# A change to a kernel

A Trainium2 kernel in raw Bass. Each change is traced through the code before it is run; then its result is given, and at the end why.

## The inputs

From the reference program:

~~~python
D_MODEL = 1024
BATCH = 1
SEQ = 1024
DEPTH = 2
DEC_BATCH = 8
DEC_SEQ = 8
PAST_LEN = 1024
PAGE_SIZE = 128
RWKV_HEAD = 64
RWKV_HEADS = D_MODEL // RWKV_HEAD
DECAY_LORA = 64
ICL_LORA = 64
GN_EPS = 64e-5
ATT_HEAD_DIM = 64
ATT_HEADS = D_MODEL // ATT_HEAD_DIM
ATT_KV_HEADS = 4
ATT_GROUP = ATT_HEADS // ATT_KV_HEADS
WINDOW = 128
BLOCK = WINDOW
ATT_SCALE = ATT_HEAD_DIM ** -0.5
NEG = -1e30
N_A = (DEPTH + 1) // 2
N_B = DEPTH // 2
ALPHA = (2 * DEPTH) ** 0.25
BETA = (8 * DEPTH) ** -0.25
LN_EPS = 1e-5
kernel_name = 'rwkv7_swa_sink_alibi_deepnorm_step'
_drawn_inputs = setup_inputs
def setup_inputs(seed: int = 0) -> dict:
    key = jax.random.key(seed)
    ks = jax.random.split(key, 26)
    f32 = jnp.float32
    D, H, N = D_MODEL, RWKV_HEADS, RWKV_HEAD
    HQ, HKV = ATT_HEADS * ATT_HEAD_DIM, ATT_KV_HEADS * ATT_HEAD_DIM
    wb = min(WINDOW, PAST_LEN)
    nrm = lambda k, shape, s: s * jax.random.normal(k, shape, f32)
    att_cols = jnp.concatenate([jnp.ones((HQ + HKV,), f32), jnp.full((HKV,), BETA, f32), jnp.ones((HQ,), f32)])
    return {
        'x_prompt': nrm(ks[0], (BATCH, SEQ, D), 1.0),
        'x_sample': nrm(ks[1], (DEC_BATCH, DEC_SEQ, D), 1.0),
        'state_wkv': nrm(ks[2], (N_A, DEC_BATCH, H, N, N), 0.3),
        'state_shift': nrm(ks[3], (N_A, DEC_BATCH, D), 1.0),
        'cache_win_k': nrm(ks[4], (N_B, DEC_BATCH, wb, ATT_KV_HEADS, ATT_HEAD_DIM), 1.0),
        'cache_win_v': nrm(ks[5], (N_B, DEC_BATCH, wb, ATT_KV_HEADS, ATT_HEAD_DIM), 1.0),
        'ln_g': 1.0 + nrm(ks[6], (DEPTH, D), 0.05),
        'ln_b': nrm(ks[7], (DEPTH, D), 0.02),
        'rwkv_mu': jax.random.uniform(ks[8], (N_A, 6, D), f32),
        'rwkv_w_in': nrm(ks[9], (N_A, 4, D, D), D ** -0.5) * jnp.array([1.0, 1.0, BETA, 1.0], f32)[None, :, None, None],
        'rwkv_w0': jax.random.uniform(ks[10], (N_A, D), f32, -6.0, 1.0),
        'rwkv_w1': nrm(ks[11], (N_A, D, DECAY_LORA), D ** -0.5),
        'rwkv_w2': nrm(ks[12], (N_A, DECAY_LORA, D), 0.5 * DECAY_LORA ** -0.5),
        'rwkv_a0': nrm(ks[13], (N_A, D), 0.3),
        'rwkv_a1': nrm(ks[14], (N_A, D, ICL_LORA), D ** -0.5),
        'rwkv_a2': nrm(ks[15], (N_A, ICL_LORA, D), 0.5 * ICL_LORA ** -0.5),
        'rwkv_k_k': 0.85 + nrm(ks[16], (N_A, D), 0.05),
        'rwkv_k_a': 1.0 + nrm(ks[17], (N_A, D), 0.05),
        'rwkv_r_k': nrm(ks[18], (N_A, H, N), 0.1),
        'rwkv_gn_g': 1.0 + nrm(ks[19], (N_A, D), 0.05),
        'rwkv_gn_b': nrm(ks[20], (N_A, D), 0.02),
        'rwkv_w_out': nrm(ks[21], (N_A, D, D), BETA * D ** -0.5),
        'att_w_in': nrm(ks[22], (N_B, D, 2 * HQ + 2 * HKV), D ** -0.5) * att_cols,
        'att_sinks': nrm(ks[23], (N_B, ATT_HEADS), 1.0),
        'att_w_out': nrm(ks[24], (N_B, HQ, D), BETA * HQ ** -0.5),
    }
def setup_inputs(seed=0):
    import zlib
    import numpy as np
    out = dict(_drawn_inputs(seed))
    spreads = {}
    factors = {'rwkv_r_k': 3.05, 'rwkv_gn_g': 6.909, 'rwkv_gn_b': 26.897, 'att_sinks': 63.059}
    for name, (base, spread) in spreads.items():
        noise = np.random.default_rng([zlib.crc32(name.encode()), seed]).standard_normal(out[name].shape)
        drawn = base * np.exp(spread * noise) if base else spread * noise
        out[name] = __import__('jax').numpy.asarray(drawn.astype(out[name].dtype))
    for name, factor in factors.items():
        out[name] = (out[name] * factor).astype(out[name].dtype)
    return out
~~~

## The kernel

This version passes the check below. Parts that the changes do not touch are left out, as marked.

~~~python
from contextlib import ExitStack
import numpy as np
import concourse.bass as bass
from concourse import mybir
F32 = mybir.dt.float32
F32R = mybir.dt.float32r
ALU = mybir.AluOpType
ACT = mybir.ActivationFunctionType
AX = mybir.AxisListType.X
D = 1024
DT = D // 128
SEQ, NB, NT = 1024, 8, 8
N = SEQ + NB * NT
TILES = SEQ // 128
H, HD = 16, 64
C = 64
KVH, G = 4, 4
WIN = 128
DECAY = -float(np.exp(-0.5))
ALPHA = 4.0 ** 0.25
SCALE = HD ** -0.5
LN_EPS, GN_EPS = 1e-5, 64e-5
PARTS = ((0, 364), (364, 364), (728, 360))
# ... lines 24 to 26 left out
class Tensors:
    def __init__(self, nc, stage, group=None):
        self.nc, self.stage, self.stack, self.sems = nc, stage, ExitStack(), []
        self.group = group
    def __enter__(self):
        return self
    def __exit__(self, *e):
        if self.group is not None:
            self.group.sems += self.sems
        elif self.sems:
            self.nc.clear_and_free_semaphores(self.sems)
            self.nc.all_engine_barrier()
        self.stack.close()
    def sb(self, name, *shape, dtype=F32):
        return self.stack.enter_context(self.nc.sbuf_tensor(f"{self.stage}_{name}", list(shape), dtype))
    def ps(self, name, *shape):
        return self.stack.enter_context(self.nc.psum_tensor(f"{self.stage}_{name}", list(shape), F32))
    def sem(self, name):
        self.sems.append(self.nc.alloc_semaphore(f"{self.stage}_{name}"))
        return self.sems[-1]
# ... lines 47 to 53 left out
def mixed_projections(nc, group, a, scr, keep, outp):
    with Tensors(nc, "mix", group) as m:
        mu, rest_mu, w0, a0 = m.sb("mu", 128, 6, DT), m.sb("rest_mu", 128, 6, DT), m.sb("w0", 128, DT), m.sb("a0", 128, DT)
        k_k, k_a, r_k = m.sb("k_k", 128, DT), m.sb("k_a", 128, DT), m.sb("r_k", 128, DT)
        headsum, headpick, ident, tiny = m.sb("headsum", 128, 128), m.sb("headpick", 128, 2), m.sb("ident", 128, 128), m.sb("tiny", 128, 1)
        lora2 = m.sb("lora2", 128, 2, 2, 128)
        wt, out = m.sb("wt", 128, 2, DT, 128), m.sb("out", 128, 2, N)
        w_high, w_low = (m.sb(x, 128, 2, DT, 128, dtype=F32R) for x in ("w_high", "w_low"))
        high, low = (m.sb(x, 128, DT, N, dtype=F32R) for x in ("high", "low"))
# ... lines 63 to 72 left out
        acc = m.ps("acc", 128, 2, 3, 512)
# ... lines 74 to 76 left out
        w_loaded, l_loaded, r_stored, g_stored, v_stored = ([m.sem(f"{x}{s}") for s in range(2)] for x in (
            "w_loaded", "l_loaded", "r_stored", "g_stored", "v_stored"))
        scaled, mixed, rounded, split, freed = (m.sem(x) for x in ("scaled", "mixed", "rounded", "split", "freed"))
        w_rounded, w_copied, w_split, acc_made, evacuated = (m.sem(x) for x in ("w_rounded", "w_copied", "w_split", "acc_made", "evacuated"))
        v_turned, v_kept, hid_acc, hid_made = (m.sem(x) for x in ("v_turned", "v_kept", "hid_acc", "hid_made"))
# ... lines 82 to 85 left out
        vec, bonused, dotted, dots_kept = (m.sem(x) for x in ("vec", "bonused", "dotted", "dots_kept"))
        r_loaded, early_stored, late_stored, reset_loaded, shift_copied = (m.sem(x) for x in (
            "r_loaded", "early_stored", "late_stored", "reset_loaded", "shift_copied"))
        V, R, K, G_ = range(4)
        JOBS = 4 * DT
# ... lines 91 to 94 left out
        VEC = 8
# ... lines 96 to 189 left out
            def _(pool):
                for j in range(DT):
                    pool.wait_ge(decayed, 3 * j + 1)
                    prompt, sample = both(decay[:, j % 2, 1])
                    pool.memset(prompt.rearrange("p (c t) -> p c t", t=C)[:, :, 0:1], 1.0).then_inc(ones_set, 1)
                    pool.memset(sample[:, :, 0:1], 1.0).then_inc(ones_set, 1)
# ... lines 196 to 576 left out
def store_tiles(eng, dram, j, row, stored):
    tiles = dram.shape[2]
    eng.dma_start(dram[0:TILES].rearrange("t p j n -> p t j n")[:, :, j, :],
                  row[:, 0:SEQ].rearrange("p (t n) -> p t n", t=TILES)).then_inc(stored, 16)
    eng.dma_start(dram[TILES, :, j, 0:NB * NT], row[:, SEQ:N]).then_inc(stored, 16)
def delta_rule(nc, group, a, scr, keep, outp, ahead):
    with Tensors(nc, "delta", group) as m:
        kr, bk = m.sb("kr", 128, 4, 2, DT, 64), m.sb("bk", 128, 2, 2, DT, 64)
        grams = m.sb("grams", 128, 3, DT, 4, 64)
        v_rows = m.sb("v_rows", 128, 3, DT, 64)
# ... lines 587 to 596 left out
        gate, gated = m.sb("gate", 128, 2, DT, 64), m.sb("gated", 128, 2, DT, 64)
# ... lines 598 to 600 left out
        block_ones, ident, unit64 = m.sb("block_ones", 128, 128), m.sb("ident", 128, 128), m.sb("unit64", 128, 64)
# ... lines 602 to 610 left out
        consts_loaded, zeroed = m.sem("consts_loaded"), m.sem("zeroed")
# ... lines 612 to 622 left out
        bonus_made, y_made, normed, y_squared, y_rooted, y_turned, y_gated = (m.sem(x) for x in (
            "bonus_made", "y_made", "normed", "y_squared", "y_rooted", "y_turned", "y_gated"))
# ... lines 625 to 628 left out
        NORM, SOLVE = 7, 15
# ... lines 630 to 1147 left out
def three_passes(pe, out, w_high, w_low, r_high, r_low, columns):
    for d in range(DT):
        for k, (w, r) in enumerate(((w_high, r_high), (w_high, r_low), (w_low, r_high))):
            mm = pe.matmul(out, w[:, d, :], r[:, d, columns], start=d == 0 and k == 0, stop=d == DT - 1 and k == 2)
    return mm
HALF = D // 2
ROW_TILES = TILES + 1
# ... lines 1155 to 1158 left out
def project_and_norm(nc, group, a, stage, weights, layer, x, parts, w, w_raw, w_raw_loaded, lines, y_tiles, x_rows, o, store, follow):
    with Tensors(nc, stage, group) as m:
        high, low = parts
        work, gain, shift, ident = lines["work"], lines["gain"], lines["shift"], lines["ident"]
        sums, less_mean, squares, root, scale = (m.sb(x, 128, ROW_TILES) for x in ("sums", "less_mean", "squares", "root", "scale"))
        eps = m.sb("eps", 128, 1)
        acc = [m.ps(f"acc{k}", 128, 512) for k in range(4)]
        turn = [m.ps(f"turn{k}", 128, 512) for k in range(4)]
# ... lines 1167 to 1169 left out
        w_high, w_low, r_high, r_low = (m.sem(x) for x in ("w_high", "w_low", "r_high", "r_low"))
        acc_made, added, summed, centred, squared, rooted, inverted, gained, normed = (m.sem(x) for x in (
            "acc_made", "added", "summed", "centred", "squared", "rooted", "inverted", "gained", "normed"))
        turned, high_kept, low_kept, stored = (m.sem(x) for x in ("turned", "high_kept", "low_kept", "stored"))
        with nc.Block() as block:
            @block.sync
            def _(sp):
# ... lines 1177 to 1181 left out
                def load_x(k):
                    half, part = k // 3, k % 3
# ... lines 1184 to 1206 left out
                if follow is not None:
                    sp.wait_ge(acc_made, ROW_TILES)
                    follow["load_first"](sp)
                    sp.wait_ge(acc_made, 2 * ROW_TILES)
                    sp.wait_ge(normed, ROW_TILES)
                    follow["sync"](sp)
                if store is not None:
                    for t in range(ROW_TILES):
                        sp.wait_ge(normed, t + 1)
                        store(sp, t, stored)
                    sp.wait_ge(stored, 16 * ROW_TILES)
# ... lines 1218 to 1223 stand in the diff
                    n = ROW_TILES * half + t
                    if half == 0:
                        pe.wait_ge(r_high, t + 1)
                    if n >= 4:
                        pe.wait_ge(added, n - 3)
                    for k, (part, weight) in enumerate(((high, 0), (low, 0), (high, 1))):
                        if half == 0 and k == 1:
                            pe.wait_ge(r_low, t + 1)
# ... lines 1232 to 1255 left out
                if follow is not None:
                    banks = (acc[2], acc[0], acc[1]), (acc[3], turn[2], turn[3])
                    def between(k):
                        if k < 2:
                            turn_rows(TILES - 1 + k)
# ... lines 1261 to 1267 stand in the diff
                    act.wait_ge(w_raw_loaded, 16 * (half + 1))
                    for d in tiles:
                        act.activation(w[half][0][:, d, :], w_raw[:, d, :], ACT.Copy).then_inc(w_high, 1)
                def round_tokens(t):
                    if y_tiles is not None:
                        act.wait_ge(y_loaded[t % 2], 16 * (t // 2 + 1))
                        n = 128 if t < TILES else NB * NT
# ... lines 1275 to 1306 left out
                act.wait_ge(r_low, ROW_TILES)
                act.wait_ge(eps_set, 1)
                for t in range(ROW_TILES):
                    sum_row(t)
                    if follow is not None and t >= 2:
                        keep_high(t - 2)
                    square_row(t)
# ... lines 1314 to 1320 stand in the diff
                    for d in tiles:
                        dve.wait_ge(w_high, DT * half + d + 1)
                        dve.tensor_tensor(w[half][1][:, d, :], w_raw[:, d, :], w[half][0][:, d, :].bitcast(F32), ALU.subtract).then_inc(w_low, 1)
                def rest_of_tokens(t):
                    dve.wait_ge(r_high, t + 1)
                    if y_tiles is not None:
                        n = 128 if t < TILES else NB * NT
# ... lines 1328 to 1369 left out
                for t in range(ROW_TILES):
                    add_rows(1, t)
                    centre_row(t)
                    if follow is not None and t >= 2:
                        keep_low(t - 2)
                    scale_row(t)
                    if follow is not None and t in (4, 6):
                        follow["split_first"](dve, t // 2 - 2)
# ... lines 1378 to 1392 stand in the diff
            sp.dma_start(wt[:, s], a["w_att"][s]).then_inc(w_loaded[s], 16)
# ... lines 1394 to 1403 stand in the diff
        dve.tensor_copy(w_high[:, s], wt[:, s]).then_inc(w_rounded, 1)
        dve.wait_ge(w_rounded, job + s + 1)
# ... lines 1406 to 1456 stand in the diff
        pv = m.ps("pv", 128, 2, 512)
        loaded = [m.sem(f"loaded{i}") for i in range(2)]
        keys_loaded = [m.sem(f"keys_loaded{i}") for i in range(2)]
        gate_loaded = [m.sem(f"gate_loaded{i}") for i in range(2)]
        v_turned, v_kept = m.sem("v_turned"), m.sem("v_kept")
# ... lines 1462 to 1468 stand in the diff
            return 128 * len(blocks(t))
        PLACE = (0, 1, 2, 3, 1, 2, 3, 1)
        with nc.Block() as block:
            @block.sync
            def _(sp):
                def load_keys(block, place, done):
                    for e in range(2):
                        for h in range(2):
                            dst = keys[64 * h:64 * h + 64, :, 128 * place:128 * place + 128].rearrange("p (i e) k -> p i e k", e=2)
                            sp.dma_start(dst[:, :, e, :], scr["ak"][block, 64 * e:64 * e + 64, :, :]).then_inc(done, 16)
                for t in range(TILES):
                    slot = t % 2
                    if t >= 2:
                        sp.wait_ge(scored, 4 * (t - 1))
                        sp.wait_ge(v_turned, t - 1)
                    sp.dma_start(q_in[:, slot], scr["aq"][t]).then_inc(loaded[slot], 16)
                    if t and PLACE[t] <= PLACE[t - 1]:
                        load_keys(t - 1, PLACE[t] - 1, keys_loaded[t % 2])
                    load_keys(t, PLACE[t], keys_loaded[t % 2])
                    sp.dma_start(v_in[:, slot], scr["av"][t]).then_inc(loaded[slot], 16)
                    if t >= 2:
# ... lines 1490 to 1511 stand in the diff
                def turn_probs(b, g):
                    pe.wait_ge(normed, 16 * b + 4 * g + 4)
                    if b or g:
                        pe.wait_ge(p_kept, 4 * b + g)
                    if g == 0:
                        pe.wait_ge(v_kept, b + 1)
                    for s in range(len(blocks(b))):
                        for h in range(4):
                            mm = pe.transpose(turn[:, s, 128 * h:128 * h + 128], score[:, b % 2, 4 * g + h, 128 * s:128 * s + 128], ident[:])
                    mm.then_inc(p_turned, 1)
# ... lines 1522 to 1530 left out
                def values(b, i):
                    pe.wait_ge(p_kept, 4 * b + 2 * i + 2)
                    if b:
                        pe.wait_ge(gated, 8 * (b - 1) + 4 * i + 4)
                    for s, k in enumerate(blocks(b)):
                        for e in range(2):
                            g = 2 * i + e
                            mm = pe.matmul(pv[64 * e:64 * e + 64, i, :], v_rows[:, k % 2, 64 * g:64 * g + 64], prob_t[:, g, s, :],
                                           start=s == 0, stop=k == b)
                    mm.then_inc(mixed, 1)
# ... lines 1541 to 1559 left out
            def _(act):
# ... lines 1561 to 1567 left out
                def raise_group(t, g):
                    act.wait_ge(lowered, 4 * t + g + 1)
                    for h in range(4 * g, 4 * g + 4):
                        act.activation(score[:, t % 2, h, 0:width(t)], score[:, t % 2, h, 0:width(t)], ACT.Exp, bias=low[:, h:h + 1],
                                       accum_out=sums[:, h:h + 1]).then_inc(raised, 1)
# ... lines 1573 to 1588 left out
            def _(dve):
# ... lines 1590 to 1622 left out
                for t in range(TILES):
                    if t >= 2:
                        dve.wait_ge(p_turned, 4 * (t - 1))
                    for g in range(KVH):
                        bias_group(t, g)
                        if g:
                            norm_group(t, g - 1)
                        if t and g % 2:
# ... lines 1631 to 1769 stand in the diff
    "gn_g": (128, DT, 64), "gn_b": (128, DT, 64), "s_sample": (128, DT, NB, 64), "w_out": (2, 128, DT, HALF),
    "ln_g": (2, 128, D), "ln_b": (2, 128, D), "x_rows": (N, D), "w_att": (20, 128, DT, 128), "w_att_out": (2, 128, DT, HALF),
    "sink": (128, H), "sink_sample": (128, 1), "k_cache": (128, NB, 2, WIN), "v_cache": (128, NB, 256),
}
_OUTS = {
    "y": (N, D), "wkv_prompt": (128, DT, 64), "wkv_sample": (128, DT, NB, 64), "shift": (NB + 1, D),
    "k_prompt": (128, 2, 128), "v_prompt": (128, 2, 128), "k_sample": (128, NB, 2, WIN), "v_sample": (WIN, NB, 256),
}
def constants():
# ... lines 1779 to 1781 left out
    before, upto = tok[:, None] < tok[None, :], tok[:, None] <= tok[None, :]
# ... lines 1783 to 1791 left out
    tables = [np.where(far < WIN, far, np.nan), np.where(own >= 0, own, np.nan)]
    bias = np.stack([np.stack([np.where(np.isnan(t), dead, -s * np.nan_to_num(t) / SCALE) for t in tables], 1)
# ... lines 1794 to 1813 left out
def program(nc, a, outp):
    scr = {}
    for name, tiles in (("g", DT), ("y", DT), ("aq", DT), ("ak", 2), ("av", 2), ("ag", DT)):
        scr[name] = nc.dram_tensor(f"scr_{name}", (TILES + 1, 128, tiles, 128), F32, kind="Internal").ap()
    for name in ("r", "xg"):
        scr[name] = nc.dram_tensor(f"scr_{name}", (DT, 128, N), F32, kind="Internal").ap()
    for name in ("kr", "bk"):
        scr[name] = nc.dram_tensor(f"scr_{name}", (TILES + 1, 128, 2, DT, 128), F32, kind="Internal").ap()
    scr["vt"] = nc.dram_tensor("scr_vt", (2 * TILES + 1, 128, DT, 64), F32, kind="Internal").ap()
    with Tensors(nc, "all") as m:
# ... lines 1824 to 1829 stand in the diff
        x, ident = m.sb("x", 128, ROW_TILES, D), m.sb("ident", 128, 128)
        tables = {"loaded": m.sem("tables_loaded"), "sink": m.sb("sink", 128, H), "ident": ident}
        def halves_of_weights(t, half):
            return tuple(t.sb(f"w{half}_{x}", 128, DT, HALF, dtype=F32R) for x in ("high", "low"))
        with Tensors(nc, "one", m) as t:
# ... lines 1835 to 1858 stand in the diff
            else:
                sp.dma_start(outp["y"][SEQ:N, :], x[128 - NB * NT:128, t, :]).then_inc(stored, 16)
        with Tensors(nc, "last", m) as t:
            high = t.sb("high", 128, DT, N, dtype=F32R)
            weights = tuple(halves_of_weights(t, half) for half in range(2))
            project_and_norm(nc, m, a, "out2", a["w_att_out"], 1, x, (high, low_of_o), weights, w_raw, w_raw_loaded, lines,
# ... lines 1865 to 1898 left out
def kernel(**inputs):
# ... lines 1900 to 1904 left out
    outp = {k: nc.dram_tensor(f"out_{k}", shape, F32, kind="ExternalOutput").ap() for k, shape in _OUTS.items()}
# ... lines 1906 to 1917 left out
~~~

## The check

Each version is built for the chip and then run in the instruction-level simulator with its race detector on. The run must end, and the outputs must be finite and agree with the reference within bounds. A version can fail by a data race, a semaphore race, a deadlock, NaN or inf, wrong values, a read of memory that it has not written, or a refusal by the build. The simulator fills memory that was never written with NaN and refuses most reads of bytes that still belong to an earlier tile.

## Change 1, to the kernel above

~~~diff
--- before.py
+++ after.py
@@ -1218,6 +1218,8 @@
             @block.gpsimd
             def _(pool):
                 pool.memset(eps[:], LN_EPS).then_inc(eps_set, 1)
+                if follow is not None:
+                    follow["pool"](pool)
             @block.tensor
             def _(pe):
                 def project(half, t):
@@ -1261,7 +1263,7 @@
                     def ready(k):
                         pe.wait_ge(added, 2 * ROW_TILES)
                         pe.wait_ge(low_kept, (6, 12, 18)[k])
-                    follow["tensor"](pe, banks, ready, between)
+                    follow["tensor"](pe, banks, turn[0:2], ready, between)
             @block.scalar
             def _(act):
                 def round_weights(half, tiles):
@@ -1314,7 +1316,7 @@
                 if follow is not None:
                     keep_high(TILES - 1)
                     keep_high(TILES)
-                    follow["scalar"](act, ((acc[2], acc[0], acc[1]), (acc[3], turn[2], turn[3])))
+                    follow["scalar"](act, ((acc[2], acc[0], acc[1]), (acc[3], turn[2], turn[3])), turn[0:2])
             @block.vector
             def _(dve):
                 def rest_of_weights(half, tiles):
@@ -1378,15 +1380,16 @@
                 if follow is not None:
                     keep_low(TILES - 1)
                     keep_low(TILES)
-                    follow["vector"](dve)
-def attention_projections(nc, group, a, scr, tables, parts, wt, weights, out):
+                    follow["vector"](dve, turn[0:2])
+def attention_projections(nc, group, a, scr, tables, parts, wt, weights, out, sample):
     m = Tensors(nc, "qkvg", group)
     r_high, r_low = parts
     w_high, w_low = weights
     w_loaded, stored = ([m.sem(f"{x}{i}") for i in range(2)] for x in ("loaded", "stored"))
     w_rounded, w_split, acc_made, evacuated, dve_turns = (m.sem(x) for x in ("w_rounded", "w_split", "acc_made", "evacuated", "dve_turns"))
-    phases = (("aq", 0, DT), ("ak", DT, 2), ("av", DT + 2, 2), ("ag", DT + 4, DT))
-    JOBS = 2 * DT + 4
+    phases = (("aq", 0, DT), ("ak", DT, 2), ("av", DT + 2, 2))
+    GATE = DT + 4
+    JOBS = GATE + DT
     group.sems += m.sems
     def load_first(sp):
         for s in range(2):
@@ -1394,10 +1397,19 @@
     def sync(sp):
         for name in ("bias", "sink"):
             sp.dma_start(tables[name][:], a[name]).then_inc(tables["loaded"], 16)
-        with sp.Fori(1, JOBS // 2) as i:
+        sample["load_caches"](sp)
+        with sp.Fori(1, GATE // 2) as i:
             for s in range(2):
                 sp.wait_ge(acc_made, 3 * (2 * i + s - 1))
                 sp.dma_start(wt[:, s], a["w_att"][2 * i + s]).then_inc(w_loaded[s], 16)
+        for n in range(GATE, JOBS):
+            sp.wait_ge(acc_made, 3 * (n - 1))
+            sp.dma_start(wt[:, n % 2], a["w_att"][n]).then_inc(w_loaded[n % 2], 16)
+            if n == GATE + 1:
+                for s in range(2):
+                    sp.wait_ge(stored[s], 32 * GATE // 2)
+                sample["load_new"](sp)
+        sample["store"](sp)
     def split(dve, i, job, s):
         dve.wait_ge(w_loaded[s], 16 * (i + 1))
         dve.sem_inc(dve_turns, 1)
@@ -1406,51 +1418,206 @@
         dve.tensor_tensor(w_low[:, s], wt[:, s], w_high[:, s].bitcast(F32), ALU.subtract).then_inc(w_split, 1)
     def split_first(dve, s):
         split(dve, 0, 0, s)
-    def vector(dve):
-        with dve.Fori(1, JOBS // 2) as i:
+    def vector(dve, spare):
+        with dve.Fori(1, GATE // 2) as i:
             for s in range(2):
                 split(dve, i, 2 * i, s)
-    def tensor(pe, banks, ready, between):
+        for n in range(GATE, JOBS):
+            split(dve, n // 2, 2 * (n // 2), n % 2)
+            sample["vector"](dve, n - GATE, spare)
+    def tensor(pe, banks, spare, ready, between):
+        def products(s, k):
+            n0, n = PARTS[k]
+            three_passes(pe, banks[s][k][:, 0:n], w_high[:, s], w_low[:, s], r_high, r_low, slice(n0, n0 + n)).then_inc(acc_made, 1)
         def body(i, job, first):
             for s in range(2):
                 pe.wait_ge(w_split, job + s + 1)
-                for k, (n0, n) in enumerate(PARTS):
+                for k in range(3):
                     if first and s == 0:
                         ready(k)
                     if not first:
                         pe.wait_ge(evacuated, 3 * (job + s - 2) + k + 1)
-                    three_passes(pe, banks[s][k][:, 0:n], w_high[:, s], w_low[:, s], r_high, r_low, slice(n0, n0 + n)).then_inc(acc_made, 1)
+                    products(s, k)
                     if first and s == 0:
                         between(k)
         body(0, 0, True)
-        with pe.Fori(1, JOBS // 2) as i:
+        with pe.Fori(1, GATE // 2) as i:
             body(i, 2 * i, False)
-    def scalar(act, banks):
+        for n in range(GATE, JOBS):
+            pe.wait_ge(w_split, n + 1)
+            for k in range(3):
+                pe.wait_ge(evacuated, 3 * (n - 2) + k + 1)
+                products(n % 2, k)
+                sample["tensor"](pe, n - GATE, k, spare)
+    def scalar(act, banks, spare):
+        def body(name, i, job, s, first):
+            if not first:
+                act.wait_ge(stored[s], 32 * i)
+            for k, (n0, n) in enumerate(PARTS):
+                act.wait_ge(acc_made, 3 * (job + s) + k + 1)
+                act.activation(out[:, s, n0:n0 + n], banks[s][k][:, 0:n], ACT.Silu if name == "ag" else ACT.Copy).then_inc(evacuated, 1)
+            act.wait_ge(evacuated, 3 * (job + s) + 3)
         for p, (name, job0, jobs) in enumerate(phases):
-            def body(i, job, first):
+            if p == 0:
                 for s in range(2):
-                    if not first:
-                        act.wait_ge(stored[s], 32 * (job0 // 2 + i))
-                    for k, (n0, n) in enumerate(PARTS):
-                        act.wait_ge(acc_made, 3 * (job + s) + k + 1)
-                        act.activation(out[:, s, n0:n0 + n], banks[s][k][:, 0:n], ACT.Silu if name == "ag" else ACT.Copy).then_inc(evacuated, 1)
-                    act.wait_ge(evacuated, 3 * (job + s) + 3)
+                    body(name, 0, 0, s, True)
+                    store_tiles(act, scr[name], s, out[:, s], stored[s])
+            with act.Fori(1 if p == 0 else 0, jobs // 2) as i:
+                for s in range(2):
+                    body(name, job0 // 2 + i, job0 + 2 * i, s, False)
                     store_tiles(act, scr[name], 2 * i + s, out[:, s], stored[s])
-            if p == 0:
-                body(0, 0, True)
-            with act.Fori(1 if p == 0 else 0, jobs // 2) as i:
-                body(i, job0 + 2 * i, False)
+        for n in range(GATE, JOBS):
+            body("ag", n // 2, 2 * (n // 2), n % 2, False)
+            store_tiles(act, scr["ag"], n - GATE, out[:, n % 2], stored[n % 2])
+            sample["scalar"](act, n - GATE, spare)
         for s in range(2):
-            act.wait_ge(stored[s], 32 * 10)
-    return {"load_first": load_first, "sync": sync, "split_first": split_first, "vector": vector, "tensor": tensor, "scalar": scalar}
-def attention(nc, group, a, scr, outp, o, tables, sample, prob_room):
+            act.wait_ge(stored[s], 32 * JOBS // 2)
+    return {"load_first": load_first, "sync": sync, "split_first": split_first, "vector": vector, "tensor": tensor, "scalar": scalar,
+            "pool": sample["pool"]}
+NEW = NB * NT
+def sample_attention(nc, group, a, scr, outp, ident, room, more_room, columns, o_sample):
+    m = Tensors(nc, "smp", group)
+    k_all, v_all, wide, bias, q_half = room
+    score, prob_t, v_rows, k_new, v_new = more_room
+    sink, top, low, sums, extra, recip = columns
+    caches_loaded, new_loaded, zeroed, widened, stored = (m.sem(x) for x in ("caches_loaded", "new_loaded", "zeroed", "widened", "stored"))
+    v_turned, v_kept, scored, biased, vec, raised, p_turned, p_kept, mixed, o_kept = (m.sem(x) for x in (
+        "v_turned", "v_kept", "scored", "biased", "vec", "raised", "p_turned", "p_kept", "mixed", "o_kept"))
+    group.sems += m.sems
+    caches = (("k_cache", k_all), ("v_cache", v_all), ("bias_sample", bias), ("sink_sample", sink))
+    NEW_LOADS = 6
+    def load_caches(sp):
+        for name, dst in caches:
+            sp.dma_start(dst[:], a[name]).then_inc(caches_loaded, 16)
+    def load_new(sp):
+        q = scr["aq"][TILES, :, :, 0:NEW]
+        for half in range(2):
+            for h in range(2):
+                dst = q_half[64 * half:64 * half + 64].rearrange("p (j h) n -> p j h n", h=2)[:, :, h, :]
+                sp.dma_start(dst, q[64 * h:64 * h + 64]).then_inc(new_loaded, 16)
+        for name, dst in (("ak", k_new), ("av", v_new)):
+            sp.dma_start(dst[:], scr[name][TILES, :, :, 0:NEW]).then_inc(new_loaded, 16)
+    def store(sp):
+        sp.wait_ge(new_loaded, 16 * NEW_LOADS)
+        sp.wait_ge(caches_loaded, 16 * len(caches))
+        for j in range(2):
+            sp.dma_start(outp["k_sample"][:, :, j, 0:WIN - NT], k_all[:, :, j, NT:WIN]).then_inc(stored, 16)
+            sp.dma_start(outp["k_sample"][:, :, j, WIN - NT:WIN], k_new[:, j, :].rearrange("p (b t) -> p b t", b=NB)).then_inc(stored, 16)
+        sp.dma_start(outp["v_sample"][0:WIN - NT], v_all[NT:WIN]).then_inc(stored, 16)
+        sp.wait_ge(v_kept, 1)
+        for b in range(NB):
+            sp.dma_start(outp["v_sample"][WIN - NT:WIN, b, :], v_rows[NT * b:NT * b + NT, :]).then_inc(stored, 16)
+        sp.wait_ge(stored, 16 * (5 + NB))
+    def pool(pool):
+        pool.wait_ge(caches_loaded, 16 * len(caches))
+        pool.memset(wide[:], 0.0).then_inc(zeroed, 1)
+        pool.wait_ge(zeroed, 1)
+        pool.wait_ge(new_loaded, 16 * NEW_LOADS)
+        for n in range(KVH):
+            p = slice(64 * (n % 2), 64 * (n % 2) + 64)
+            for b in range(NB):
+                pool.tensor_copy(wide[p, n // 2, b, 32 * n:32 * n + 32].rearrange("p (g t) -> p g t", g=G),
+                                 q_half[p, G * n:G * n + G, NT * b:NT * b + NT]).then_inc(widened, 1)
+    def tensor(pe, job, k, banks):
+        def score_sequence(b):
+            if b < 2:
+                pe.wait_ge(v_kept, 1)
+            else:
+                pe.wait_ge(biased, b - 1)
+            for j in range(2):
+                pe.matmul(banks[b % 2][:, 0:WIN], wide[:, j, b, :], k_all[:, b, j, :], start=j == 0, stop=j == 1)
+            for j in range(2):
+                mm = pe.matmul(banks[b % 2][:, WIN:WIN + NEW], wide[:, j, b, :], k_new[:, j, :], start=j == 0, stop=j == 1)
+            mm.then_inc(scored, 1)
+        def turn_probs(b):
+            if b >= 4:
+                pe.wait_ge(p_kept, b // 2 - 1)
+            at = 256 * (b % 2)
+            pe.transpose(banks[b // 2 % 2][:, at:at + 128], score[:, b, 0:WIN], ident[:])
+            mm = pe.transpose(banks[b // 2 % 2][0:NEW, at + 128:at + 256], score[:, b, WIN:WIN + NEW], ident[:])
+            if b % 2:
+                mm.then_inc(p_turned, 1)
+        def values(j):
+            pe.wait_ge(p_kept, NB // 2)
+            if j:
+                pe.wait_ge(o_kept, NB)
+            for b in range(NB):
+                o = banks[b // 4][:, 128 * (b % 4):128 * (b % 4) + 128]
+                pe.matmul(o, v_all[:, b, 128 * j:128 * j + 128], prob_t[:, b, 0, :], start=True, stop=False)
+                mm = pe.matmul(o, v_rows[0:NEW, 128 * j:128 * j + 128], prob_t[0:NEW, b, 1, :], start=False, stop=True)
+            mm.then_inc(mixed, 1)
+        if (job, k) == (2, 0):
+            pe.wait_ge(new_loaded, 16 * NEW_LOADS)
+            for j in range(2):
+                mm = pe.transpose(banks[0][0:NEW, 128 * j:128 * j + 128], v_new[:, j, :], ident[:])
+            mm.then_inc(v_turned, 1)
+        if job == 3 or (job, k) == (4, 0):
+            if (job, k) == (3, 0):
+                pe.wait_ge(caches_loaded, 16 * len(caches))
+                pe.wait_ge(widened, KVH * NB)
+            for b in range(2):
+                score_sequence(2 * (3 * (job - 3) + k) + b)
+        if job == 6 and k < 2:
+            if k == 0:
+                pe.wait_ge(vec, 5)
+            for b in range(4):
+                turn_probs(4 * k + b)
+        if job == 7 and k != 1:
+            values(k // 2)
+    def scalar(act, job, banks):
+        if job == 2:
+            act.wait_ge(v_turned, 1)
+            act.activation(v_rows[0:NEW], banks[0][0:NEW, 0:256], ACT.Copy).then_inc(v_kept, 1)
+        if job == 4:
+            act.wait_ge(vec, 2)
+            for b in range(NB):
+                act.activation(score[:, b, :], score[:, b, :], ACT.Exp, bias=low[:, b:b + 1], accum_out=sums[:, b:b + 1]).then_inc(raised, 1)
+            act.activation(extra[:], low[:], ACT.Exp, bias=sink[:]).then_inc(raised, 1)
+        if job == 5:
+            for c in range(NB // 2):
+                act.wait_ge(p_turned, c + 1)
+                bank = banks[c % 2]
+                act.activation(prob_t[:, 2 * c:2 * c + 2, 0, :], bank[:, :].rearrange("p (b s n) -> p b s n", b=2, s=2)[:, :, 0, :], ACT.Copy)
+                act.activation(prob_t[0:NEW, 2 * c:2 * c + 2, 1, :], bank[0:NEW, :].rearrange("p (b s n) -> p b s n", b=2, s=2)[:, :, 1, :], ACT.Copy).then_inc(p_kept, 1)
+    def vector(dve, job, banks):
+        if job == 4:
+            dve.wait_ge(caches_loaded, 16 * len(caches))
+            for b in range(NB):
+                dve.wait_ge(scored, b + 1)
+                dve.tensor_tensor_reduce(score[:, b, :], banks[b % 2][:, 0:WIN + NEW], bias[:, b, :], SCALE, -1e30,
+                                         ALU.add, ALU.max, top[:, b:b + 1]).then_inc(biased, 1)
+            dve.wait_ge(biased, NB)
+            dve.tensor_scalar(low[:], top[:], sink[:], None, ALU.max).then_inc(vec, 1)
+            dve.wait_ge(vec, 1)
+            dve.tensor_scalar(low[:], low[:], -1.0, None, ALU.mult).then_inc(vec, 1)
+        if job == 5:
+            dve.wait_ge(raised, NB + 1)
+            dve.tensor_tensor(sums[:], sums[:], extra[:], ALU.add).then_inc(vec, 1)
+            dve.wait_ge(vec, 3)
+            dve.reciprocal(recip[:], sums[:]).then_inc(vec, 1)
+            dve.wait_ge(vec, 4)
+            scale = recip[:, :].rearrange("p (b o) -> p b o", o=1).broadcast_to([128, NB, WIN + NEW])
+            dve.tensor_tensor(score[:], score[:], scale, ALU.mult).then_inc(vec, 1)
+        if job == 7:
+            for j in range(2):
+                dve.wait_ge(mixed, j + 1)
+                for c in range(2):
+                    for n in (2 * j, 2 * j + 1):
+                        src = banks[c][64 * (n % 2):64 * (n % 2) + 64, :].rearrange("p (b r) -> p b r", b=4)[:, :, 32 * n:32 * n + 32]
+                        src = src.rearrange("p b (i h t) -> p i h b t", i=2, h=2)
+                        for h in range(2):
+                            dst = o_sample[64 * h:64 * h + 64, 2 * n:2 * n + 2, 32 * c:32 * c + 32].rearrange("p i (b t) -> p i b t", b=4)
+                            dve.tensor_copy(dst, src[:, :, h]).then_inc(o_kept, 1)
+    return {"load_caches": load_caches, "load_new": load_new, "store": store, "pool": pool, "tensor": tensor, "scalar": scalar, "vector": vector}
+def attention(nc, group, a, scr, outp, o, tables, o_sample, ahead):
     with Tensors(nc, "att", group) as m:
         q_in, keys = m.sb("q_in", 128, 2, DT, 128), m.sb("keys", 128, KVH, 4 * 128)
         v_in, gate = m.sb("v_in", 128, 2, 2, 128), m.sb("gate", 128, 2, DT, 128)
         v_rows = m.sb("v_rows", 128, 2, 256)
         bias, sink, ident, small_loaded = (tables[x] for x in ("bias", "sink", "ident", "loaded"))
         score = m.sb("score", 128, 2, H, 256)
-        prob_t = prob_room[:].rearrange("p (g s) n -> p g s n", s=2)
+        prob_t = m.sb("prob_t", 128, KVH, 2, 512)
+        gate_sample = m.sb("gate_sample", 128, DT, NB * NT)
         top, low, sums, extra = (m.sb(x, 128, H) for x in ("top", "low", "sums", "extra"))
         sc = m.ps("sc", 128, 2, 2, 512)
         turn = m.ps("turn", 128, 2, 512)
@@ -1462,7 +1629,8 @@
         scored, biased, topped, lowered, sunk = (m.sem(x) for x in ("scored", "biased", "topped", "lowered", "sunk"))
         raised, totalled, inverted, normed = (m.sem(x) for x in ("raised", "totalled", "inverted", "normed"))
         p_turned, p_kept, mixed, gated = (m.sem(x) for x in ("p_turned", "p_kept", "mixed", "gated"))
-        copied = m.sem("copied")
+        copied, own_loaded = m.sem("copied"), m.sem("own_loaded")
+        own_gated = m.sem("own_gated")
         def blocks(t):
             return (t,) if t == 0 else (t - 1, t)
         def width(t):
@@ -1490,22 +1658,18 @@
                         sp.wait_ge(gated, 8 * (t - 1))
                     sp.dma_start(gate[:, slot], scr["ag"][t]).then_inc(gate_loaded[slot], 16)
                     if t == 1:
-                        load_sample(sp, a, scr, sample)
+                        sp.dma_start(gate_sample[:], scr["ag"][TILES, :, :, 0:NB * NT]).then_inc(own_loaded, 16)
+                        ahead(sp)
                 sp.dma_start(outp["k_prompt"], scr["ak"][TILES - 1]).then_inc(copied, 16)
                 sp.dma_start(outp["v_prompt"], scr["av"][TILES - 1]).then_inc(copied, 16)
                 sp.wait_ge(copied, 32)
             @block.gpsimd
             def _(pool):
-                pool.memset(sample["wide"][:], 0.0).then_inc(sample["zeroed"], 1)
                 for t in range(TILES):
                     for g in range(KVH):
                         pool.wait_ge(inverted, 4 * t + g + 1)
                         for h in range(4 * g, 4 * g + 4):
                             pool.tensor_scalar(score[:, t % 2, h, 0:width(t)], score[:, t % 2, h, 0:width(t)], sums[:, h:h + 1], None, ALU.mult).then_inc(normed, 1)
-                    if t == TILES // 2:
-                        pool.wait_ge(normed, 16 * t + 16)
-                        widen_sample(pool, sample)
-                        pool.wait_ge(sample["widened"], KVH * NB)
             @block.tensor
             def _(pe):
                 pe.wait_ge(small_loaded, 32)
@@ -1631,139 +1795,11 @@
                             gate_group(t - 1, g - 1)
                             gate_group(t - 1, g)
                     norm_group(t, KVH - 1)
+                    if t == 1:
+                        dve.wait_ge(own_loaded, 16)
+                        dve.tensor_tensor(o[:, :, SEQ:N], o_sample[:], gate_sample[:], ALU.mult).then_inc(own_gated, 1)
                 for g in range(KVH):
                     gate_group(TILES - 1, g)
-NEW = NB * NT
-def sample_buffers(m):
-    t = {
-        "q_half": m.sb("q_half", 128, H, NEW),
-        "wide": m.sb("wide", 128, 2, NB, 128),
-        "k_all": m.sb("k_all", 128, NB, 2, WIN), "k_new": m.sb("k_new", 128, 2, NEW), "v_new": m.sb("v_new", 128, 2, NEW),
-        "v_all": m.sb("v_all", 128, NB, 256), "gate": m.sb("gate", 128, DT, NEW), "bias": m.sb("bias", 128, NB, WIN + NEW),
-        "sink": m.sb("sink", 128, 1),
-    }
-    return {**t, **{name: m.sem(f"sample_{name}") for name in ("loaded", "zeroed", "widened")}}
-SAMPLE_LOADS = 11
-def load_sample(sp, a, scr, t):
-    q = scr["aq"][TILES, :, :, 0:NEW]
-    for half in range(2):
-        for h in range(2):
-            dst = t["q_half"][64 * half:64 * half + 64].rearrange("p (j h) n -> p j h n", h=2)[:, :, h, :]
-            sp.dma_start(dst, q[64 * h:64 * h + 64]).then_inc(t["loaded"], 16)
-    for name, src in (("k_new", scr["ak"][TILES, :, :, 0:NEW]), ("v_new", scr["av"][TILES, :, :, 0:NEW]),
-                      ("gate", scr["ag"][TILES, :, :, 0:NEW]), ("k_all", a["k_cache"]), ("v_all", a["v_cache"]),
-                      ("bias", a["bias_sample"]), ("sink", a["sink_sample"])):
-        sp.dma_start(t[name][:], src).then_inc(t["loaded"], 16)
-def widen_sample(pool, t):
-    pool.wait_ge(t["zeroed"], 1)
-    pool.wait_ge(t["loaded"], 16 * SAMPLE_LOADS)
-    for n in range(KVH):
-        p = slice(64 * (n % 2), 64 * (n % 2) + 64)
-        for b in range(NB):
-            pool.tensor_copy(t["wide"][p, n // 2, b, 32 * n:32 * n + 32].rearrange("p (g t) -> p g t", g=G),
-                             t["q_half"][p, G * n:G * n + G, NT * b:NT * b + NT]).then_inc(t["widened"], 1)
-def sample_attention(nc, group, a, scr, outp, o, tables, t, ahead):
-    wide, k_all, k_new, v_new, v_all, gate, bias, sink, loaded, widened = (t[x] for x in (
-        "wide", "k_all", "k_new", "v_new", "v_all", "gate", "bias", "sink", "loaded", "widened"))
-    with Tensors(nc, "smp", group) as m:
-        v_rows = m.sb("v_rows", NEW, 256)
-        score = m.sb("score", 128, NB, WIN + NEW)
-        prob_t = m.sb("prob_t", 128, 2, 2, 128)
-        ident, ident_loaded = tables["ident"], tables["loaded"]
-        top, low, sums, extra, recip = (m.sb(x, 128, NB) for x in ("top", "low", "sums", "extra", "recip"))
-        sc, turn = m.ps("sc", 128, 2, 512), m.ps("turn", 128, 2, 512)
-        pv = m.ps("pv", 128, 4, 512)
-        v_turned, v_kept = m.sem("v_turned"), m.sem("v_kept")
-        scored, biased, vec, raised, p_turned, p_kept, mixed, gated = (m.sem(x) for x in (
-            "scored", "biased", "vec", "raised", "p_turned", "p_kept", "mixed", "gated"))
-        stored = m.sem("stored")
-        with nc.Block() as block:
-            @block.sync
-            def _(sp):
-                ahead(sp)
-                sp.wait_ge(loaded, 16 * SAMPLE_LOADS)
-                for j in range(2):
-                    sp.dma_start(outp["k_sample"][:, :, j, 0:WIN - NT], k_all[:, :, j, NT:WIN]).then_inc(stored, 16)
-                    sp.dma_start(outp["k_sample"][:, :, j, WIN - NT:WIN], k_new[:, j, :].rearrange("p (b t) -> p b t", b=NB)).then_inc(stored, 16)
-                sp.dma_start(outp["v_sample"][0:WIN - NT], v_all[NT:WIN]).then_inc(stored, 16)
-                sp.wait_ge(v_kept, 1)
-                for b in range(NB):
-                    sp.dma_start(outp["v_sample"][WIN - NT:WIN, b, :], v_rows[NT * b:NT * b + NT, :]).then_inc(stored, 16)
-                sp.wait_ge(stored, 16 * (5 + NB))
-            @block.tensor
-            def _(pe):
-                pe.wait_ge(loaded, 16 * SAMPLE_LOADS)
-                pe.wait_ge(ident_loaded, 32)
-                for j in range(2):
-                    mm = pe.transpose(turn[0:NEW, 0, 128 * j:128 * j + 128], v_new[:, j, :], ident[:])
-                mm.then_inc(v_turned, 1)
-                pe.wait_ge(widened, KVH * NB)
-                for b in range(NB):
-                    if b >= 2:
-                        pe.wait_ge(biased, b - 1)
-                    for j in range(2):
-                        pe.matmul(sc[:, b % 2, 0:WIN], wide[:, j, b, :], k_all[:, b, j, :], start=j == 0, stop=j == 1)
-                    for j in range(2):
-                        mm = pe.matmul(sc[:, b % 2, WIN:WIN + NEW], wide[:, j, b, :], k_new[:, j, :], start=j == 0, stop=j == 1)
-                    mm.then_inc(scored, 1)
-                pe.wait_ge(v_kept, 1)
-                pe.wait_ge(vec, 5)
-                def turn_probs(b):
-                    if b >= 2:
-                        pe.wait_ge(p_kept, b - 1)
-                    pe.transpose(turn[:, b % 2, 0:128], score[:, b, 0:WIN], ident[:])
-                    pe.transpose(turn[0:NEW, b % 2, 128:256], score[:, b, WIN:WIN + NEW], ident[:]).then_inc(p_turned, 1)
-                turn_probs(0)
-                for b in range(NB):
-                    if b + 1 < NB:
-                        turn_probs(b + 1)
-                    pe.wait_ge(p_kept, b + 1)
-                    for j in range(2):
-                        out = pv[:, 2 * j + b // 4, 128 * (b % 4):128 * (b % 4) + 128]
-                        pe.matmul(out, v_all[:, b, 128 * j:128 * j + 128], prob_t[:, b % 2, 0, :], start=True, stop=False)
-                        mm = pe.matmul(out, v_rows[:, 128 * j:128 * j + 128], prob_t[0:NEW, b % 2, 1, :], start=False, stop=True)
-                    mm.then_inc(mixed, 1)
-            @block.scalar
-            def _(act):
-                act.wait_ge(v_turned, 1)
-                act.activation(v_rows[:], turn[0:NEW, 0, 0:256], ACT.Copy).then_inc(v_kept, 1)
-                act.wait_ge(vec, 2)
-                for b in range(NB):
-                    act.activation(score[:, b, :], score[:, b, :], ACT.Exp, bias=low[:, b:b + 1], accum_out=sums[:, b:b + 1]).then_inc(raised, 1)
-                act.activation(extra[:], low[:], ACT.Exp, bias=sink[:]).then_inc(raised, 1)
-                for b in range(NB):
-                    act.wait_ge(p_turned, b + 1)
-                    if b >= 2:
-                        act.wait_ge(mixed, b - 1)
-                    act.activation(prob_t[:, b % 2, 0, :], turn[:, b % 2, 0:128], ACT.Copy)
-                    act.activation(prob_t[0:NEW, b % 2, 1, :], turn[0:NEW, b % 2, 128:256], ACT.Copy).then_inc(p_kept, 1)
-            @block.vector
-            def _(dve):
-                dve.wait_ge(loaded, 16 * SAMPLE_LOADS)
-                for b in range(NB):
-                    dve.wait_ge(scored, b + 1)
-                    dve.tensor_tensor_reduce(score[:, b, :], sc[:, b % 2, 0:WIN + NEW], bias[:, b, :], SCALE, -1e30,
-                                             ALU.add, ALU.max, top[:, b:b + 1]).then_inc(biased, 1)
-                dve.wait_ge(biased, NB)
-                dve.tensor_scalar(low[:], top[:], sink[:], None, ALU.max).then_inc(vec, 1)
-                dve.wait_ge(vec, 1)
-                dve.tensor_scalar(low[:], low[:], -1.0, None, ALU.mult).then_inc(vec, 1)
-                dve.wait_ge(raised, NB + 1)
-                dve.tensor_tensor(sums[:], sums[:], extra[:], ALU.add).then_inc(vec, 1)
-                dve.wait_ge(vec, 3)
-                dve.reciprocal(recip[:], sums[:]).then_inc(vec, 1)
-                dve.wait_ge(vec, 4)
-                scale = recip[:, :].rearrange("p (b o) -> p b o", o=1).broadcast_to([128, NB, WIN + NEW])
-                dve.tensor_tensor(score[:], score[:], scale, ALU.mult).then_inc(vec, 1)
-                dve.wait_ge(mixed, NB)
-                for n in range(KVH):
-                    for h in range(2):
-                        src = pv[64 * (n % 2):64 * (n % 2) + 64, 2 * (n // 2):2 * (n // 2) + 2, :]
-                        src = src.rearrange("p c (b r) -> p (c b) r", b=4)[:, :, 32 * n:32 * n + 32].rearrange("p b (i h t) -> p i h b t", i=2, h=2)[:, :, h]
-                        for i in range(2):
-                            p = slice(64 * h, 64 * h + 64)
-                            dve.tensor_tensor(o[p, 2 * n + i, SEQ:N].rearrange("p (b t) -> p b t", b=NB), src[:, i],
-                                              gate[p, 2 * n + i, :].rearrange("p (b t) -> p b t", b=NB), ALU.mult).then_inc(gated, 1)
 _INS = {
     "xpad": (128, DT, XPAD), "mu": (128, 6, DT), "w0": (128, DT), "a0": (128, DT), "lora1": (128, 2, DT, 64),
     "lora2": (DT, 64, 2, 128), "w_in": (4, DT, 128, DT, 128), "k_k": (128, DT), "k_a": (128, DT), "r_k": (128, DT),
@@ -1824,6 +1860,9 @@
         keep = {"bonus": m.sb("bonus", 128, 2 * TILES + 1, DT), "ends": m.sb("ends", 128, DT, SEQ // C),
                 "ends_sample": m.sb("ends_sample", 128, DT, NB)}
         mixed_projections(nc, None, a, scr, keep, outp)
+        with Tensors(nc, "sample_rows", m) as t:
+            more_room = (t.sb("score", 128, NB, WIN + NEW), t.sb("prob_t", 128, NB, 2, 128), t.sb("v_rows", 128, 256),
+                         t.sb("k_new", 128, 2, NEW), t.sb("v_new", 128, 2, NEW))
         w_raw, w_raw_loaded = m.sb("w_raw", 128, DT, HALF), m.sem("w_raw_loaded")
         w_out_loaded = m.sem("w_out_loaded")
         delta_rule(nc, None, a, scr, keep, outp, lambda sp: sp.dma_start(w_raw[:], a["w_out"][0]).then_inc(w_out_loaded, 16))
@@ -1835,24 +1874,26 @@
             second = halves_of_weights(t, 1)
         with Tensors(nc, "two", m) as t:
             low_of_o = t.sb("low", 128, DT, N, dtype=F32R)
-        o = m.sb("o", 128, DT, N)
+        with Tensors(nc, "sample", m) as t:
+            room = (t.sb("k_all", 128, NB, 2, WIN), t.sb("v_all", 128, NB, 256), t.sb("wide", 128, 2, NB, 128),
+                    t.sb("bias", 128, NB, WIN + NEW), t.sb("q_half", 128, H, NEW))
+        o, o_sample = m.sb("o", 128, DT, N), m.sb("o_sample", 128, DT, NEW)
         with Tensors(nc, "norm", m) as t:
             lines = {"work": t.sb("work", 128, 2, D), "gain": t.sb("gain", 128, D), "shift": t.sb("shift", 128, D), "ident": ident}
         tables["bias"] = m.sb("bias", 128, H, 2, 128)
+        columns = m.sb("sample_sink", 128, 1), *(m.sb(f"sample_{x}", 128, NB) for x in ("top", "low", "sums", "extra", "recip"))
+        sample = sample_attention(nc, m, a, scr, outp, ident, room, more_room, columns, o_sample)
         with Tensors(nc, "one_first", m) as t:
             first = halves_of_weights(t, 0)
         with Tensors(nc, "qkvg_room", m) as t:
             wt, out = t.sb("wt", 128, 2, DT, 128), t.sb("out", 128, 2, N)
             weights = tuple(t.sb(f"w_{x}", 128, 2, DT, 128, dtype=F32R) for x in ("high", "low"))
             parts = tuple(t.sb(f"r_{x}", 128, DT, N, dtype=F32R) for x in ("high", "low"))
-            follow = attention_projections(nc, m, a, scr, tables, parts, wt, weights, out)
+            follow = attention_projections(nc, m, a, scr, tables, parts, wt, weights, out, sample)
             project_and_norm(nc, m, a, "out1", a["w_out"], 0, x, parts, (first, second), w_raw, w_out_loaded, lines,
                              scr["y"], a["x_rows"], None, None, follow)
-        with Tensors(nc, "sample", m) as t:
-            sample = sample_buffers(t)
-            attention(nc, m, a, scr, outp, o, tables, sample, w_raw)
-            sample_attention(nc, m, a, scr, outp, o, tables, sample,
-                             lambda sp: sp.dma_start(w_raw[:], a["w_att_out"][0]).then_inc(w_raw_loaded, 16))
+        attention(nc, m, a, scr, outp, o, tables, o_sample,
+                  lambda sp: sp.dma_start(w_raw[:], a["w_att_out"][0]).then_inc(w_raw_loaded, 16))
         def store_rows(sp, t, stored):
             if t < TILES:
                 sp.dma_start(outp["y"][128 * t:128 * t + 128, :], x[:, t, :]).then_inc(stored, 16)
~~~

### Trace

1. Hunks in order.
- `project_and_norm`: Pool gains `follow["pool"]`; PE, ACT and DVE followers receive `turn[0:2]`.
- `attention_projections`: `GATE = 12`, `JOBS = 20`. Jobs 12 to 19 are unrolled with sample work between them. SP gains cache loads, new-row loads and stores.
- `sample_attention`: becomes callbacks using `room`, `more_room`, `columns`, two spare PSUM banks and 15 semaphores.
- `attention`: own `prob_t`, `gate_sample`, `own_loaded`, `own_gated`. Pool loses its sample work, and `ahead` moves here.
- The old sample functions go. `program` places the rooms, `o_sample` and `columns`.

2. `more_room` lies where `w_raw` is allocated next. Its bytes are 6144 + 8192 + 1024 + 512 + 512 = 16384, and `w_raw` is 8·512·4 = 16384. Does sample work overwrite live weights? The first writes there are `load_new` at n = 13, after `acc_made` 36 and `stored[s]` 192. The first follow product waits `added` for 18 rows, by which time both halves were rounded and multiplied. The room is free. The next `w_raw` load is `ahead`, in the attention block, and attention now has its own `prob_t`.

3. `room` is 8192 + 8192 + 8192 + 6144 + 4096 = 34816, and `o` is 8·1088·4 = 34816. They coincide. `second` (32768) starts at the same place, since "one" and "two" are closed before. Do the cache DMAs overwrite `second` while PE reads it? `sp.wait_ge(acc_made, 2 * ROW_TILES)` stands before `follow["sync"](sp)`, so all 18 projections are done. Pool's memset of `wide` waits `caches_loaded` 64, so it is also later. `o` is written only in the next block.

4. Space at out1: parts 69632, wt/out/weights 33280, bias 16384, o 34816, o_sample 2048, x 36864, ident 512, sink 64, w_raw 16384, keep 1312, columns 164, the stage's small columns 184. The sum is 211644 bytes. Rounding the small columns to 32 bytes gives about 211850. The Trainium skill gives about 208 KiB usable, 212992 bytes, so it fits with about 1.1 KiB left. Lines 1167 to 1169 are left out and could hold another allocation. Attention drops the 37 KiB sample set and gains 18 KiB, so it is smaller.

5. Projection counts. `Fori(1, 6)` covers jobs 2 to 11. At n = 12, SP waits `acc_made` 33 (jobs 0 to 10) and loads slot 0; at n = 19 it waits 54. `split(dve, n // 2, 2 * (n // 2), n % 2)` waits 16·(n//2+1) on its slot and `w_rounded` n+1. PE waits `w_split` n+1 and `evacuated` 3(n−2)+k+1. ACT waits `stored[s]` 32·(n//2). The final wait is 320, ten jobs per slot. All agree.

6. Can `stored[s] >= 192` be met by a later job's stores? Job 12 or 13 waits that same 192 on ACT before overwriting `out` and issuing its stores. Only jobs 0 to 11 can supply the first 192. Hence `load_new` reads finished `aq`, `ak`, `av`. It makes 4 + 2 loads, matching `NEW_LOADS = 6`.

7. Are the spare banks still held by `turn_rows`? `ready(2)` waits `low_kept` 18 after the first two `between` calls. With nine row tiles at two per tile, this covers the last turned rows; a low part also needs its high part. The exact increments are left out. The first spare use is at n = 14, far after. Projection banks are `acc` and `turn[2:4]`, disjoint from these.

8. Deadlock, jobs 2 to 4. At (2,0) PE waits `new_loaded` 96; SP issues those loads after n = 13 and needs only jobs up to 11. ACT takes `v_turned` after body 14, giving `v_kept`. At n = 15, k = 1, `score_sequence(2)` waits `biased` 1, which DVE produces only after `split(16)`. That split needs SP's load at `acc_made` 45, jobs 0 to 14, already reached. DVE then biases sequence 0. Sequences 3 to 5 follow; (4,0) needs `w_split` 17, already made, and gives sequences 6 and 7. `scored` reaches 8 and `vec` 2. No cycle.

9. Jobs 4 to 6. ACT does body 16, then waits `vec` 2 and gives `raised` 9. DVE does `split(17)` (load at 48) before waiting 9, then makes `vec` 5. ACT job 5 waits `p_turned`, produced by PE at n = 18. Does PE need ACT's later evacuation? Products 18 need `evacuated` 49 and 50, job 16, already done. `split(18)` follows `vec` 5 on DVE and its load needs 51, also met. `turn_probs(4)` waits `p_kept` 1, which ACT gives after `p_turned` 1; b = 6 waits 2. This closes.

10. Job 7. Products 19 need `evacuated` up to 54, job 17, evacuated before ACT's job 5 callback. `values(0)` waits `p_kept` 4, protecting both banks. DVE, after `split(19)`, makes 2·2·2 = 8 copies per j. PE waits `o_kept` 8 before `values(1)`; DVE's second set waits `mixed` 2. Total 16, with no reader in the bank being rewritten.

11. PSUM flags. `values` starts a group per 128 columns in one bank. Does `start` spoil a neighbour? The Trainium skill's PSUM page says that first-in-group clears bits, not data, over the bank. Each two-matmul group is finished before the next starts, so its data stays. The score groups at 0:128 and 128:192 do likewise.

12. Shapes and reads. Transposes of [128,64] go to partitions 0:64; ACT reads `bank[0:NEW]` and PE reads `prob_t[0:NEW, b, 1]`, so the unwritten half is untouched. `v_rows` is used only at 0:64. The output copy has source p,i,b,t with steps 16,128,1 and destination `[64, 2, 4, 8]`; head 4n+2i+h lands at partition 64h, tile 2n+i. It covers all eight tiles, all 64 columns and both partition halves. It has one tensor input, from PSUM on VectorE, which is legal. `wide` is zeroed, `zeroed` waited, then 32 copies give `widened` 32.

13. Stores: 4 + 1 + 8 = 13 DMAs, waited as `5 + NB`. The `v_rows` stores follow `v_kept`.

14. Attention. `gate_sample` is read from `ag`, whose stores ended with the 320 waits. DVE at t = 1 waits `own_loaded` 16; SP reaches that load without needing that DVE step. The multiply writes only `o[:, :, SEQ:N]`, outside the prompt columns. `own_gated` has no waiter, so the order of this write and of `o_sample` across blocks rests on the block's end, which is not printed. Six later tiles lie between this multiply and that end. The removed Pool waits served only the removed widening; `normed` is still counted 16 per tile.

15. Weighing: no fault was found. The riskiest new access is the cache DMA over `second`, closed by `sp.wait_ge(acc_made, 2 * ROW_TILES)`. Next is the cross-engine chain in jobs 3 to 7, which advances at every wait. Residual risk is the thin SBUF margin and the left-out lines. The forecast is that the version passes.

Verdict before the run: it passes the check (chance of passing: 85 in 100).

### Result

The version passed the check. It also gave the right result on a Trainium2 chip.

## Why change 1 passed

A near version deadlocked:

~~~text
DeadlockException: Deadlock detected!
simulate(): machine quiescent with 53 timeline(s) still parked — deadlock:
  core 0 I-13999: parked on SemWait { wait: SyncWait { sync_type: semaphore, id: 124, ant_name: Some("qkvg_acc_made"), wait_mode: sem_ge_imm, wait_value: Some(45), wait_reg: None }, receive_overhead_ns: 0 }
  core 0 I-15202: parked on SemWait { wait: SyncWait { sync_type: semaphore, id: 109, ant_name: Some("smp_v_kept"), wait_mode: sem_ge_imm, wait_value: Some(1), wait_reg: None }, receive_overhead_ns: 29 }
[cut]
~~~

From that version to this one (the hunks that bear on the fault; 4 others are left out):

~~~diff
--- before.py
+++ after.py
@@ -1552,16 +1552,16 @@
                 mm = pe.transpose(banks[0][0:NEW, 128 * j:128 * j + 128], v_new[:, j, :], ident[:])
             mm.then_inc(v_turned, 1)
-            pe.wait_ge(widened, KVH * NB)
-        if job == 2 and k or job == 3 and k < 2:
-            if (job, k) == (2, 1):
+        if job == 3 or (job, k) == (4, 0):
+            if (job, k) == (3, 0):
                 pe.wait_ge(caches_loaded, 16 * len(caches))
+                pe.wait_ge(widened, KVH * NB)
             for b in range(2):
-                score_sequence(2 * (3 * (job - 2) + k - 1) + b)
-        if job == 5 and k < 2:
+                score_sequence(2 * (3 * (job - 3) + k) + b)
+        if job == 6 and k < 2:
             if k == 0:
                 pe.wait_ge(vec, 5)
             for b in range(4):
                 turn_probs(4 * k + b)
-        if job == 6 and k != 1:
+        if job == 7 and k != 1:
             values(k // 2)
     def scalar(act, job, banks):
~~~

The rule comes from the code: PE runs in program order, so a wait placed between two products of a job must not depend on that job's last product. `v_kept` is raised on ACT in `if job == 2:`, after `body("ag", 14, ...)` in effect, and that body waits `acc_made` 43, 44 and 45. Count 45 is the third product of job 14.

The near version called `score_sequence(0)` at `(job, k) == (2, 1)`, after only 44 products. `score_sequence` begins with `pe.wait_ge(v_kept, 1)`, so PE could not issue product 45, and ACT could not reach the copy that raises `v_kept`. The message shows both sides: parked on `qkvg_acc_made` 45 and on `smp_v_kept` 1. It does not name the engines. The 45 is likely ACT's or SP's, since SP also waits 45 before loading job 16. By the printed code the `v_kept` wait is PE's: SP reaches the one in `store` only after its wait for `acc_made` 54, and it is held at 45.

This version scores under `if job == 3 or (job, k) == (4, 0):`. All 45 products precede the first score, so ACT finishes body 14, copies `v_rows` and releases PE. The later score waits close too: `biased` 1 needs `split` of job 16, whose load needs the same 45.

The trace in hindsight. The forecast was right. Step 8 decided it: it puts `v_kept` after ACT's body 14 and the first scores in job 3. It does not spell out that body 14 needs `acc_made` 45, which is exactly the count the near version could not reach. Steps 9 and 10 follow the rest of the chain, and their counts recompute. The result settles the thin space margin of step 4 and the deadlock question. Step 4's total, step 7's increments of `low_kept` and step 14's block end rested on left-out lines or code not printed; the run passed with them, on the simulator and on the chip.

To carry over. When work is slotted between the products of a pipelined job, check for each wait inserted on PE that the engine raising it does not first wait for a later product of that same job.
